# A change to a kernel

A Trainium2 kernel in raw Bass. Each change is traced through the code before it is run; then its result is given, and at the end why.

## The inputs

From the reference program:

~~~python
D_MODEL = 1024
BATCH = 1
SEQ = 1024
DEPTH = 1
D_MIX = D_MODEL
M_HEADS = 4
M_DH = 96
M_W = M_HEADS * M_DH
M_CHUNK = 64
M_CONV = 4
A_HEADS = 6
A_KV = 2
A_DH = 64
A_W = A_HEADS * A_DH
A_KVW = A_KV * A_DH
WINDOW = 128
S_HEADS = 4
S_DH = 64
S_W = S_HEADS * S_DH
S_BLOCK = 128
EPS = 1e-6
SPLITS = (M_W, M_W, M_HEADS, M_HEADS, M_W,
          A_W, A_KVW, A_KVW, A_W,
          S_W, S_W, S_W, S_W)
N_IN = int(sum(SPLITS))
OFFSETS = tuple(int(o) for o in np.cumsum(SPLITS)[:-1])
DEPTH_2 = 2
N_EVEN = (DEPTH_2 + 1) // 2
N_ODD = DEPTH_2 // 2
NSA_HEADS = 8
HEAD_DIM = 64
KV_GROUPS = 2
HEADS_PER_GROUP = NSA_HEADS // KV_GROUPS
N_BRANCH = 3
CMP_BLOCK = 32
CMP_STRIDE = 16
CMP_HIDDEN = 128
SEL_BLOCK = 64
SEL_TOPK = 8
WINDOW_2 = 512
Q_BLOCK = 128
FORCE_BONUS = 1e4
NEG = -1e30
POOL_WIDTH = D_MODEL // 2
POOL_WINDOWS = (2, 4, 8, 16)
POOL_GROUPS = len(POOL_WINDOWS)
POOL_GROUP_DIM = POOL_WIDTH // POOL_GROUPS
NSA_WIDTH = NSA_HEADS * HEAD_DIM
CONV_WIDTH = 31
def setup_inputs(seed=0):
    out = dict(first_inputs(seed))
    for name, value in second_inputs(seed + 1).items():
        if name != "x":
            out[name + "_2"] = value
    return out
def setup_inputs(seed=0):
    import zlib
    import numpy as np
    out = dict(_drawn_inputs(seed))
    spreads = {}
    factors = {'g_post': 2.948,
     'm_conv_b': 6.396,
     'm_b_i': 64.0,
     'm_norm_g': 4.623,
     'm_skip': 7.615,
     'a_sinks': 43.937,
     'cmp_pos_k_2': 29.645,
     'conv_b_pw1_2': 6.078,
     'conv_b_dw_2': 3.332,
     'conv_ln_b_2': 6.388,
     'conv_b_pw2_2': 3.951,
     'cmp_pos_v_2': 3.131}
    for name, (base, spread) in spreads.items():
        noise = np.random.default_rng([zlib.crc32(name.encode()), seed]).standard_normal(out[name].shape)
        drawn = base * np.exp(spread * noise) if base else spread * noise
        out[name] = __import__('jax').numpy.asarray(drawn.astype(out[name].dtype))
    for name, factor in factors.items():
        out[name] = (out[name] * factor).astype(out[name].dtype)
    return out
~~~

## The kernel

This version passes the check below. Parts that the changes do not touch are left out, as marked.

~~~python
import concourse.bass as bass
from concourse import mybir
from contextlib import ExitStack
F32 = mybir.dt.float32
F32R = mybir.dt.float32r
ALU = mybir.AluOpType
ACT = mybir.ActivationFunctionType
AX = mybir.AxisListType
P = 128
S = 1024
D = 1024
KC = D // P
TB = S // P
EPS = 1e-6
# ... lines 15 to 31 left out
FC = FF // P
# ... lines 33 to 35 left out
GC = 256
G_N = FF // GC
G_T = 3 * G_N
SLOT = KC * VGW
(V_C, V_BMOD, V_GPRE, V_GPOST, V_MIX, V_FFN, V_BPW1, V_BDW, V_LNG, V_LNB, V_BPW2) = (
    0, 8, 32, 40, 48, 64, 80, 96, 104, 112, 120)
# ... lines 42 to 44 left out
N_COLS = 448
# ... lines 46 to 49 left out
def build(nc, x, c, w_mod, b_mod, g_pre, g_post, w_in, m_conv_w, m_conv_b, m_wq, m_wk, m_b_i, m_b_f,
# ... lines 51 to 55 left out
    with ExitStack() as ctx:
# ... lines 57 to 59 left out
        def place(name, shape, offset, dtype=F32):
            size = 4
            for n in shape[1:]:
                size *= n
            assert offset + size <= ARENA, name
            return nc.alloc_sbuf_tensor_at(name, shape, dtype, offset=base + offset)
        def sem(name):
            return ctx.enter_context(nc.semaphore(name))
        A_RING = 4 * KC * S
        A_SC = A_RING + 4 * 2 * SLOT
        A_SMALL = A_SC + 4 * 4 * S
        A_MAIN = A_SMALL + 4352
        A_BIG = A_MAIN + 4 * KC * S
        A_DISTS = A_BIG + 4 * FC * S
        xt = place("xt", [P, KC, S], 0)
        qt = place("qt", [P, N_H, S], 0, F32R)
        ring = place("ring", [P, 2, SLOT], A_RING)
        ring_parts = place("ring_parts", [P, 2, SLOT], A_RING, F32R)
        sc = place("sc", [P, 4, S], A_SC)
        cols = place("cols", [P, N_COLS], A_SMALL)
        ident = place("ident", [P, P], A_SMALL + 1792)
        ones = place("ones", [P, P], A_SMALL + 2304)
        stat = place("stat", [P, 16, 4], A_SMALL + 2816)
        misc = place("misc", [P, 288], A_SMALL + 3072)
        ht = place("ht", [P, KC, S], A_MAIN)
        big = place("big", [P, FC * S], A_BIG)
        dists = place("dists", [P, S + 640], A_DISTS)
        tri = place("tri", [P, P], A_DISTS + 4 * (S + 640))
# ... lines 88 to 97 stand in the diff
        band = dists[:, S:S + 640]
        ps = ctx.enter_context(nc.psum_tensor("ps", [P, 4096], F32))
        def bank(b, n=1):
            return ps[:, 512 * b:512 * (b + n)]
        def part(a, shape=None, parts=P):
            n = 1
            for s_ in shape:
                n *= s_
            v = big[0:parts, a:a + n]
# ... lines 107 to 112 left out
        mod_at = [ring[:, 0, 0:3 * D], ring[:, 1, 0:3 * D], flat_ht[:, 4096:4096 + 3 * D], part(19456, (3 * D,)),
# ... lines 114 to 175 left out
        flat_sc = sc[:, :, :].rearrange("p a b -> p (a b)")
        tap_tiles = flat_sc[:, 0:3 * CONV_W * 32].rearrange("p (c t n) -> p c t n", c=3, t=CONV_W)
        stacked = flat_sc[:, 3 * CONV_W * 32:3 * CONV_W * 32 + 32]
# ... lines 179 to 184 stand in the diff
        s.w_used = sem("w_used")
        s.par_in = sem("par_in")
        s.x_in = sem("x_in")
# ... lines 188 to 202 left out
        s.rs_wide = sem("rs_wide")
        s.sum_done = sem("sum_done")
        s.h_mul = sem("h_mul")
# ... lines 206 to 211 stand in the diff
        s.m_ok = sem("m_ok")
        s.act_hi = sem("act_hi")
        s.act_ready = sem("act_ready")
# ... lines 215 to 222 left out
        s.g_out = sem("g_out")
# ... lines 224 to 226 left out
        s.gate_out = sem("gate_out")
        s.gate_free = sem("gate_free")
# ... lines 229 to 309 left out
        g_free = [sem("g_free0"), sem("g_free1")]
# ... lines 311 to 324 left out
        T_MIX = len(tiles)
        tiles += [1] * KC
        T_F = []
# ... lines 328 to 330 left out
        T_PW2 = len(tiles)
# ... lines 332 to 345 left out
        def raw_of(t):
            return ring[:, t % 2, 0:KC * P]
        def parts_of(t):
            return [ring_parts[:, t % 2, KC * P * (1 + p_):KC * P * (2 + p_)] for p_ in range(2)]
        def slot(t, parts=P):
            return ring[0:parts, t % 2, :]
        def tile_of(t, k, n):
# ... lines 353 to 359 stand in the diff
        J_IN = 0
        J_ATT = J_IN + 4 + 4
        J_OUT = J_ATT + 3 + 3 + 2 + 4
        J_NIN = J_OUT + 8
        J_MIX = J_NIN + 2 + 4 + 2 + 4 + 4
        J_PW2 = J_MIX + 8
# ... lines 366 to 369 left out
        def unit(kind, i, h, q, k, w, v, dist=None, slope=1.0, gate=None, g=0, first=True, last=True):
# ... lines 371 to 395 left out
        def nsa_table():
            units, banks, pieces, turns, rows = [], [0] * 4, 0, 0, 0
# ... lines 398 to 443 left out
        N_F, N_PW = (0, FC + KC), FC
        N_A = (0, FC)
        N_DOWN = (8, 8 + 8 * G_N)
# ... lines 447 to 453 stand in the diff
        def filling(f):
            c_, half = f // 2, slice(512 * (f % 2), 512 * (f % 2) + 512)
            o = 6 if f == 1 else 7 if f < 10 else 6 + f % 2
# ... lines 457 to 472 left out
        def _(sp):
# ... lines 474 to 483 left out
            def tile(t, *pairs):
                if t >= 2:
                    sp.wait_ge(*freed(t))
                else:
                    sp.wait_ge(s.mod_used, 5 + t)
                for dst, src in pairs:
                    load(dst, src, w_ready[t % 2])
# ... lines 491 to 526 left out
            for i in range(2):
                t = T_YM + i
                sp.wait_ge(s.g_out, J_ATT + 10 + i + 1)
# ... lines 530 to 535 left out
            for at, kind in enumerate(NIN_TILES):
# ... lines 537 to 546 left out
                elif kind == "q":
                    qt = tile_of(t, KC, 256).rearrange("p k (r two d) -> p k r two d", two=2, d=N_D)
                    tile(t, *[(qt[:, :, r_, two, :], nin_v[:, :, c0:c0 + 64]) for two in range(2) for r_ in range(2)
                              for c0 in (256 * two + 128 * i + 64 * r_,)])
                else:
                    tile(t, (tile_of(t, 16, P), (cmp_k_w1_2, cmp_v_w1_2)[i][0].rearrange("(i q) n -> q i n", q=P)))
# ... lines 553 to 557 left out
            for i in range(KC):
                t = T_MIX + i
                tile(t, (tile_of(t, KC, P), mo_v[:, :, P * i:P * i + P]))
            def ffn_tiles(l):
                gv = ffn_w_gate_2[l].rearrange("(k p) n -> p k n", p=P)
# ... lines 563 to 572 stand in the diff
                            t = t0 + 2 + 3 * r + j
                            sp.wait_ge(s.w_split, i * 6 + (W_S[l] + t - 1 - t0))
                            dst = tile_of(t, KC, GC) if j < 2 else tile_of(t, 2, D)
                            src = ((gv, uv)[j][:, :, bass.ds(i * (2 * GC) + GC * (r + 1), GC)] if j < 2
                                   else dv[:, bass.ds(i * 4 + 2 * r, 2), :])
                            load(dst, src, w_ready[t % 2])
                t = t0 + LAST
                tile(t, (tile_of(t, 2, D), dv[:, FC - 2:FC, :]))
# ... lines 581 to 588 left out
            for i in range(KC):
                t = T_PW2 + i
                if i < 2:
                    sp.wait_ge((s.gate_out, s.up_out)[i], N_PW + KC)
# ... lines 593 to 600 left out
        def _(pe):
# ... lines 602 to 604 left out
            def group(j):
                if j >= 2:
                    pe.wait_ge(g_free[j % 2], j // 2)
                return bank(2 * (j % 2), 2)
            def feature_chunk(j, w, kk, src, m, norm=None, between=None):
                o = group(j)
                for half in range(2):
                    if half and between is not None:
                        between()
                    for k in range(kk):
                        if norm is not None and half == 0:
                            pe.wait_ge(s.h_ok, H_OK[norm] + k + 1)
                        last = mm(o[0:m, 512 * half:512 * half + 512], w(k), src(k)[:, 512 * half:512 * half + 512],
                                  start=k == 0, stop=k == kk - 1)
                last.then_inc(s.g_out, 1)
            def used():
                pe.drain().then_inc(s.w_used, 1)
            def spread(n):
                pe.wait_ge(s.rs_made, n + 1)
                for t in range(TB):
                    last = mm(ps[:, 3072 + P * t:3072 + P * t + P], root_col[:, t:t + 1].to_broadcast([P, P]), ident[:, :],
                              start=True, stop=True)
                last.then_inc(s.rs_wide, 1)
            pe.wait_ge(s.const_ok, 2)
            pe.wait_ge(s.x_in, 32)
            for k in range(KC):
# ... lines 631 to 633 left out
                if k == 2:
                    pe.wait_ge(s.par_in, 16 * N_PAR)
                    for i, (n, o) in enumerate(((128, 0), (128, 128), (128, 256), (32, V_CW), (32, V_POS))):
                        last = pe.transpose(ps[:, o:o + n], sc[0:n, 3, P * i:P * i + P], ident[0:n, 0:n])
                    last.then_inc(s.par_up, 1)
                    spread(0)
# ... lines 640 to 643 left out
            def idle_products(count):
                for _ in range(count):
                    mm(ps[:, 2560:2560 + N_COLS], ones[:, :], cols[:, :], start=True, stop=True)
            def column_sums(n):
                pe.wait_ge(s.sq_used, 8 * n)
                for t in range(TB):
# ... lines 650 to 656 stand in the diff
                spread(n)
            pe.wait_ge(s.x_turned, KC)
            pe.wait_ge(s.mod_used, KC)
# ... lines 660 to 664 left out
            stage(pe, "loaded")
            hs = lambda k: ht[:, k, :]
            j = [J_IN]
            def wide(t, n, c0, m, count, norm=None):
                w = tile_of(t, KC, n)
                for i in range(count):
# ... lines 671 to 673 left out
            def tokens(t, n, c0, m, per, stride):
                w = tile_of(t, KC, n)
                for i in range(TB // per):
# ... lines 677 to 681 left out
                    last.then_inc(s.g_out, 1)
                    j[0] += 1
            def gates_turned():
                pe.wait_ge(g_free[0], (J_IN + 4) // 2 + 1)
# ... lines 686 to 700 left out
            def split_chunk(j_, t, m, norm=None, between=None):
                pe.wait_ge(s.w_split, splits(t))
                w, o = split_of(t, m), group(j_)
                order = [(half, k) for half in range(2) for k in range(KC)]
                if norm is not None:
                    order = [(half, k) for k in range(KC) for half in range(2)]
                for half, k in order:
                    if norm is not None and half == 0:
                        pe.wait_ge(s.h_ok, H_OK[norm] + k + 1)
# ... lines 710 to 714 left out
                last.then_inc(s.g_out, 1)
            def split_tokens(j_, pair, n, count):
                pe.wait_ge(s.big_split, count)
                hi, lo = (w.rearrange("p (k n) -> p k n", k=KC) for w in pair)
                for i in range(TB // 2):
# ... lines 720 to 725 left out
                    last.then_inc(s.g_out, 1)
# ... lines 727 to 753 left out
            def queries_keys(t):
# ... lines 755 to 757 left out
                else:
                    pe.wait_ge(s.qk_in, 32)
                    pe.wait_ge(s.cu_ok, M_H)
                    for j_ in range(2):
                        pe.wait_ge(g_free[j_], J_ATT // 2)
# ... lines 763 to 909 left out
            def compress(t, kv):
# ... lines 911 to 915 left out
                pe.wait_ge(g_free[(J_NIN + kv) % 2], (J_NIN + kv) // 2 + 1)
# ... lines 917 to 1016 left out
            stage(pe, "mixer_attended")
# ... lines 1018 to 1020 left out
            for g in range(4):
# ... lines 1022 to 1024 left out
                    o = 2048 + 1024 * (g % 2) + 512 * half
                    last = mm(ps[:, o:o + 512], wp[:, g, :], u[:, g, 16 + 512 * half:16 + 512 * half + 512],
                              start=True, stop=True)
# ... lines 1028 to 1059 stand in the diff
                q = 3 * group_ - 1 if group_ else 0
                n = N_F[l] + 2 * group_
                for kind in range(2):
                    t = T_F[l] + q + kind
                    pe.wait_ge(s.w_split, i * 6 + (W_S[l] + q + kind + 1))
                    hi, lo = (w_part[p_][:, t % 2, :].rearrange("p (k n) -> p k n", k=KC) for p_ in range(2))
                    if group_:
                        for m in range(2):
                            pe.wait_ge((s.gate_free, s.up_free)[kind], i * 4 + (n + m))
                            pe.wait_ge(s.down_free, i * 16 + (N_DOWN[l] + 8 * (group_ - 2) + 4 + 2 * kind + m + 1))
                    order = [(k, m, half) for m in range(2) for half in range(2) for k in range(KC)]
# ... lines 1071 to 1083 stand in the diff
                pe.wait_ge(s.act_ready, i * 4 + (N_A[l] + 2 * group_ + 2))
                t = T_F[l] + q
                hi, lo = (w_part[p_][:, t % 2, :].rearrange("p (k n) -> p k n", k=2) for p_ in range(2))
                for c_ in range(KC):
                    if after and c_ < 4:
                        pe.wait_ge((s.gate_free, s.up_free)[c_ // 2], i * 4 + (N_F[l] + 2 * group_ + 2 + c_ % 2 + 2))
                    else:
                        pe.wait_ge(s.down_free, i * 16 + (N_DOWN[l] + 8 * group_ + c_ - 3))
                    for half in range(2):
                        for k in range(2):
                            for p_, (wp_, rp_) in enumerate(PASSES):
                                last = split_mm(bank(2 * (c_ % 4) + half), p_, (hi, lo)[wp_][:, k, P * c_:P * c_ + P],
                                                act_part[rp_][:, group_ % 2, k, 512 * half:512 * half + 512],
                                                k == 0, k == 1)
                    last.then_inc(s.down_out, 1)
            def ffn(l, norm):
                gates_and_ups(l, 0, 0, norm)
                with nc.tensor.Fori(0, (G_N - 1) // 2) as i:
                    for r in range(2):
                        gates_and_ups(l, i, 1 + r)
                        downs(l, i, r, True)
                downs(l, 0, G_N - 1, False)
# ... lines 1106 to 1111 left out
            def tap_sums(c_, parity):
                n = PE_CONV[c_]
                for t in range(CONV_W):
                    plane, m = (t + parity) % 2, (t + parity) // 2
                    for i in range(4):
                        rows = slice(32 * i, 32 * i + 32)
                        j_ = t % 4
# ... lines 1119 to 1149 left out
            for p_ in range(KC // 2):
                pe.wait_ge(s.sq_used, 8 * 4 + 2 * p_ + 2)
                for t in range(TB):
                    last = mm(ps[:, 3072 + t:3073 + t], sc[:, 2 + p_ % 2, P * t:P * t + P], ones[:, 0:1],
                              start=p_ + t == 0, stop=p_ == KC // 2 - 1, skip_group_check=True)
# ... lines 1155 to 1162 stand in the diff
            def out_tile(t):
                if t >= 3:
                    pe.wait_ge(out_copied(t - 3), (t - 3) // 2 + 1)
                for k in range(KC):
                    last = mm(ps[:, 1024 * (t % 3) + P * k:1024 * (t % 3) + P * k + P], xt[:, k, P * t:P * t + P],
# ... lines 1168 to 1171 left out
            column_sums(7)
# ... lines 1173 to 1175 left out
        def _(a):
# ... lines 1177 to 1190 left out
            f(misc[:, 8:16], misc[:, 8:16], ACT.Silu).then_inc(s.c_act, 1)
# ... lines 1192 to 1221 left out
            def root(n, eps=EPS):
                if n == 5:
                    a.wait_ge(s.ln_sum, KC // 2)
                else:
                    a.wait_ge(s.sum_done, n - (n > 5))
                f(root_sum, ps[:, 3072:3072 + TB], ACT.Sqrt, bias=eps, scale=1.0 / D).then_inc(s.rs_ready, 1)
# ... lines 1228 to 1231 left out
            f(root_sum, misc[:, 264:272], ACT.Sqrt, bias=EPS, scale=1.0 / D).then_inc(s.rs_ready, 1)
            for k in range(KC):
                b = 2 + 2 * (k % 2)
                a.wait_ge(s.tr_done, k + 1)
                f(xt[:, k, :], bank(b, 2), ACT.Copy).then_inc(s.x_turned, 1)
            stage(a, "loaded")
            a.dma_start(x_kept, xt[:, :, :]).then_inc(s.x_spilled, 16)
            def high(t, n=KC * P):
                a.wait_ge(w_ready[t % 2], arrives[t])
                f(parts_of(t)[0][:, 0:n], raw_of(t)[:, 0:n], ACT.Copy).then_inc(s.w_hi, 1)
            high(T_MU, KC * M_D)
            for k in range(KC):
                a.wait_ge(s.h_mul, k + 1)
                f(hin[0][:, k, :], xr[:, k, :], ACT.Copy).then_inc(s.h_hi, 1)
            a.wait_ge(s.mvg_in, 16)
            f(mvg[0], mvg_raw, ACT.Copy).then_inc(s.big_hi, 1)
            high(T_MU + 1, KC * M_D)
            def copy_out(j, jobs):
                for outs, m, per, stride, pieces, funcs, scale in jobs:
                    a.wait_ge(s.g_out, j + 1)
# ... lines 1252 to 1260 left out
                    last.then_inc(g_free[j % 2], 1)
# ... lines 1262 to 1265 left out
            def silu(h):
                a.wait_ge(s.conv_done, h + 1)
                f(cu[:, h, :], cu[:, h, :], ACT.Silu, bias=cols[0:M_D, V_CB + h:V_CB + h + 1]).then_inc(s.cu_ok, 1)
            copied = [0]
            def fill_copies(upto):
                while copied[0] < upto // 8:
# ... lines 1272 to 1274 left out
                    f(z, bank(o)[0:m, :], ACT.Copy).then_inc(s.fill_free, 1)
# ... lines 1276 to 1311 left out
            def queries_keys(t):
# ... lines 1313 to 1315 left out
                f(mq[:, t % 2, :], ps[0:M_D, 512:1024], ACT.Copy, scale=M_D ** -0.5).then_inc(s.qk_copied, 1)
                f(mkt(t), ps[0:M_D, 1024:1536], ACT.Copy).then_inc(s.qk_copied, 1)
            queries_keys(0)
            fill_copies(FILLED(-1))
            for t in range(TB):
# ... lines 1321 to 1326 left out
                f(intra, ps[:, 2560:2560 + 388], ACT.Copy).then_inc(s.mintra, 1)
# ... lines 1328 to 1335 left out
            f(mst[:, 3], mst[:, 2], ACT.Sqrt, bias=EPS, scale=1.0 / M_D).then_inc(s.ms_root, 1)
# ... lines 1337 to 1343 left out
            f(av_part[0], av_raw, ACT.Copy).then_inc(s.big_hi, 1)
# ... lines 1345 to 1357 left out
            def copy_pt(n, un):
# ... lines 1359 to 1363 left out
                f(sc[0:e, 2 + n % 2, 0:P * blocks], ps[0:e, 2048:2048 + P * blocks], ACT.Copy).then_inc(s.pt_copied, 1)
            def first_copies(kind, i):
                for f_ in range(ym_at(kind, i) // M_H, ym_at(kind, i + 1) // M_H):
                    a.wait_ge(s.ym_out, f_ + 1)
                    f(ht[:, f_ // 2, 512 * (f_ % 2):512 * (f_ % 2) + 512], bank(ym_bank(f_)), ACT.Copy)\
                        .then_inc(s.ym_copied, 1)
            def soft_attention(units, n0):
                N = len(units)
                for i in range(N + LAG):
                    if i < N:
# ... lines 1374 to 1378 left out
                        f(row, row, ACT.Exp, bias=r[:, 0:1], scale=-1.0, accum_out=r[:, 1:2]).then_inc(s.exp_done, 1)
# ... lines 1380 to 1403 left out
            a.dma_start(xt[:, :, :], x_kept).then_inc(s.x_back, 16)
            for k in range(KC):
                j = J_OUT + k
                a.wait_ge(g_free[j % 2], j // 2 + 1)
# ... lines 1408 to 1413 left out
            a.dma_start(x_kept, xt[:, :, :]).then_inc(s.x_spilled, 16)
            root(2)
            stage(a, "x_1")
            def queries(j, i):
                a.wait_ge(s.g_out, j + 1)
# ... lines 1419 to 1421 left out
                f(qt[0:64, i, :], src[0:64, :], ACT.Copy, scale=N_D ** -0.5 / n_slope(i)).then_inc(s.q_high, 1)
                f(qt[64:128, 4 + i, :], src[64:128, :], ACT.Copy, scale=N_D ** -0.5 / n_slope(i + 4)).then_inc(s.q_high, 1)
            def keys(j, br):
                a.wait_ge(s.g_out, j + 1)
# ... lines 1426 to 1437 left out
            for kv, pairs in enumerate((pairs_k, pairs_v)):
                j = J_NIN + kv
                a.wait_ge(s.g_out, j + 1)
# ... lines 1441 to 1445 left out
                last.then_inc(g_free[j % 2], 1)
# ... lines 1447 to 1458 left out
            def n_exps(un):
# ... lines 1460 to 1466 left out
                else:
                    row = ht[:, 4 + un.row % 4, 0:un.w]
                    f(row, row, ACT.Exp, bias=r[:, 0:1], scale=-1.0).then_inc(s.n_exp, 1)
            def n_copies(un):
                for m, (_, blocks) in enumerate(un.pieces):
                    t, p_ = un.turn + m, un.piece + m
                    a.wait_ge(s.n_turned, t + 1)
                    if p_ >= 4:
                        a.wait_ge(s.n_summed, p_ - 3)
                    f(pt[:, 512 * (p_ % 4):512 * (p_ % 4) + P * blocks],
                      ps[:, 2048 + 512 * (t % 2):2048 + 512 * (t % 2) + P * blocks], ACT.Copy).then_inc(s.n_copied, 1)
            for step in range(N_NSA + 6):
                if step < N_NSA:
                    n_exps(nsa_units[step])
                if step == N_NSA:
                    a.dma_start(xt[:, :, :], x_kept).then_inc(s.x_back, 16)
                if 0 <= step - 2 < N_NSA:
                    n_copies(nsa_units[step - 2])
                if step - 6 in nsa_last:
# ... lines 1486 to 1488 left out
                    f(no[:, :, P * NSA_ORDER[i]:P * NSA_ORDER[i] + P],
                      bank(4 + t % 2).rearrange("p (c t) -> p c t", c=4), ACT.Copy).then_inc(s.n_copied, 1)
            stage(a, "mixer_attended")
            def norm_high(norm, k):
                a.wait_ge(s.h_mul, H_MUL[norm] + k + 1)
                f(h_part[0][:, k, :], sc[:, k % 2, :], ACT.Copy).then_inc(s.h_hi, 1)
            for k in range(4):
                f(h_part[0][:, k, :], no[:, k, :], ACT.Copy).then_inc(s.m_hi, 1)
            for g in range(4):
                a.wait_ge(s.pool_mm, g + 1)
                f(h_part[0][:, 4 + g, :], ps[:, 2048 + 1024 * (g % 2):3072 + 1024 * (g % 2)], ACT.Copy,
# ... lines 1500 to 1528 stand in the diff
                        gates(l, i, 1 + r)
                for k in range(KC):
                    a.wait_ge(s.down_free, N_DOWN[l] + 8 * (G_N - 1) + k + 1)
                    square(norm + 1, k, xt)
                root(norm + 1)
            a.nop().then_inc(s.gate_free, 1)
            ffn(0, 3)
            stage(a, "x_3")
            high(T_PW1)
            for k in range(KC):
                norm_high(4, k)
                if k == 0:
                    high(T_PW1 + 1)
            for n in range(KC):
                a.wait_ge(s.gate_out, N_PW + n + 1)
# ... lines 1544 to 1546 left out
                f(sg, bank(0, 2), ACT.Sigmoid, bias=cols[:, V_BPW1 + 8 + n:V_BPW1 + 9 + n]).then_inc(s.gate_free, 1)
# ... lines 1548 to 1550 left out
            for c_, n in enumerate(PE_CONV):
# ... lines 1552 to 1558 left out
                for turn, parity in enumerate((1, 0)):
                    a.wait_ge(s.fold_out, 2 * c_ + turn + 1)
                    f(zc[:, n, parity, :], bank(4 * parity), ACT.Identity,
                      bias=cols[:, V_BDW + n:V_BDW + n + 1]).then_inc(s.zc_ok_pe, 1)
# ... lines 1563 to 1568 left out
            high(T_PW2)
            high(T_PW2 + 1)
            root(5, LN_EPS)
            for k in range(KC):
                a.wait_ge(s.h_mul, H_MUL[5] + k + 1)
                shift, gain = cols[:, V_LNB + k:V_LNB + k + 1], cols[:, V_LNG + k:V_LNG + k + 1]
                f(planes(h_part[0][:, k, :]), zc[:, k], ACT.Silu, bias=shift, scale=gain)
# ... lines 1576 to 1583 stand in the diff
                a.wait_ge(s.ft_done, t + 1)
                f(ht[:, t, :], bank(2 * (t % 3), 2), ACT.Copy, scale=root_col[:, t:t + 1]).then_inc(s.out_even, 1)
        @block.vector
        def _(v):
            tt, ts, stt = v.tensor_tensor, v.tensor_scalar, v.scalar_tensor_tensor
            mul, add, sub, mx = ALU.mult, ALU.add, ALU.subtract, ALU.max
# ... lines 1590 to 1601 left out
            def sum_square(n, k):
                if k == 0:
                    return
                v.wait_ge(s.sq_ready, 8 * (n - 1) + k + 1)
                if k == 1:
                    tt(sc[:, 2, :], sc[:, 0, :], sc[:, 1, :], add).then_inc(s.sq_used, 2)
                else:
                    v.wait_ge(s.sq_used, 8 * (n - 1) + k)
                    tt(sc[:, 2, :], sc[:, 2, :], sc[:, k % 2, :], add).then_inc(s.sq_used, 1)
            def added_and_squared(n, put):
                for k in range(KC + 1):
                    if k < KC:
                        put(k)
                    if k >= 1:
                        sum_square(n, k - 1)
            def root(n):
                v.wait_ge(s.rs_ready, n + 1)
                v.reciprocal(root_col, root_sum).then_inc(s.rs_made, 1)
                if 0 < n < 7:
                    v.wait_ge(s.rs_wide, n + 1)
            def weighed(k):
# ... lines 1623 to 1626 left out
                else:
                    v.wait_ge(s.mod_used, k)
                    stt(mod_sum, mod_at[k], misc[:, 8 + k:9 + k], mod_sum, mul, add).then_inc(s.mod_used, 1)
# ... lines 1630 to 1634 left out
            v.tensor_copy(cols[:, :], ps[:, 0:N_COLS]).then_inc(s.cols_ok, 1)
# ... lines 1636 to 1657 left out
            def scaled(src, g0, dst, gains=cols, made=s.h_ok):
                for k in range(KC):
                    stt(dst[:, k, :], src[:, k, :], gains[:, g0 + k:g0 + k + 1], bank(6, 2), mul, mul).then_inc(made, 1)
            stage(v, "loaded")
            def low(t, n=KC * P):
                v.wait_ge(s.w_hi, splits(t))
                hi, lo = parts_of(t)
                tt(lo[:, 0:n], raw_of(t)[:, 0:n], hi[:, 0:n].bitcast(F32), sub).then_inc(s.w_split, 1)
            low(T_MU, KC * M_D)
            for k in range(KC + 1):
                if k < KC:
                    ts(xr[:, k, :], xr[:, k, :], misc[:, 40 + k:41 + k], misc[:, 16 + k:17 + k], mul, add).then_inc(s.h_mul, 1)
                if k >= 1:
                    v.wait_ge(s.h_hi, k)
                    tt(hin[1][:, k - 1, :], xr[:, k - 1, :], hin[0][:, k - 1, :].bitcast(F32), sub).then_inc(s.h_ok, 1)
            gate_columns()
            v.wait_ge(s.big_hi, 1)
            tt(mvg[1], mvg_raw, mvg[0].bitcast(F32), sub).then_inc(s.big_split, 1)
# ... lines 1676 to 1683 left out
            def convolved(h):
                jm = J_IN + (h + 4 if h else 0)
                v.wait_ge(g_free[jm % 2], jm // 2 + 1)
# ... lines 1687 to 1784 left out
            tt(av_part[1], av_raw, av_part[0].bitcast(F32), sub).then_inc(s.big_split, 1)
# ... lines 1786 to 1854 left out
            def second_parts(k):
                j = J_OUT + k
                v.wait_ge(s.g_out, j + 1)
                tt(ht[:, k, :], bank(2 * (j % 2), 2), ht[:, k, :], add).then_inc(g_free[j % 2], 1)
# ... lines 1859 to 1862 left out
            def first_added(k):
                chain(stt(ht[:, k, :], ht[:, k, :], misc[:, 48 + k:49 + k], bank(6, 2), mul, mul))
                tt(xt[:, k, :], xt[:, k, :], ht[:, k, :], add).then_inc(s.x_add, 1)
# ... lines 1866 to 1871 left out
            def queries_low(j, i):
# ... lines 1873 to 1876 left out
                stt(qt[0:64, 4 + i, :], src[64:128, :], N_D ** -0.5 / n_slope(i + 4), qt[64:128, 4 + i, :].bitcast(F32),
                    mul, sub).then_inc(g_free[j % 2], 1)
            def keys_low(j, br, count):
                src = bank(2 * (j % 2), 2)
                v.wait_ge(s.k_high, count)
# ... lines 1882 to 1886 left out
                ins.then_inc(g_free[j % 2], 1)
# ... lines 1888 to 1895 left out
            for g in range(2):
# ... lines 1897 to 1899 left out
                tt(kc[:, 2 + g, 0:N_CMP], src, kc[:, g, 0:N_CMP].bitcast(F32), sub).then_inc(s.cmp_copied, 1)
# ... lines 1901 to 1977 left out
            stage(v, "mixer_attended")
            for k in range(4):
                v.wait_ge(s.m_hi, k + 1)
                tt(h_part[1][:, k, :], no[:, k, :], h_part[0][:, k, :].bitcast(F32), sub).then_inc(s.m_ok, 1)
            for g in range(4):
                v.wait_ge(s.m_hi, 5 + g)
                stt(h_part[1][:, 4 + g, :], ps[:, 2048 + 1024 * (g % 2):3072 + 1024 * (g % 2)],
# ... lines 1985 to 2015 stand in the diff
                    v.wait_ge(s.up_free, i * 4 + (n + 2))
                    v.tensor_copy(hi, row).then_inc(s.act_hi, 1)
                    v.wait_ge(s.act_hi, i * 4 + (c_ + 1))
                    tt(lo, row, hi.bitcast(F32), sub).then_inc(s.act_ready, 1)
            def add_down(l, i, group_, k):
                v.wait_ge(s.down_out, i * 16 + (N_DOWN[l] - 8 + 8 * group_ + k + 1))
                v.wait_ge(s.down_free, i * 16 + (N_DOWN[l] + 8 * (group_ - 1) + k + 1))
                tt(xt[:, k, :], bank(2 * (k % 4), 2), xt[:, k, :], add).then_inc(s.down_free, 1)
            def middle(l, i, group_, add_before=True):
                q = 3 * group_ - 1
                if add_before:
                    split_tile(l, i, q)
# ... lines 2028 to 2034 stand in the diff
                for k in range(KC + 1):
                    if k < KC:
                        if k >= 2:
                            v.wait_ge(s.h_ok, H_OK[norm] + k - 1)
                        stt(sc[:, k % 2, :], xt[:, k, :], cols[:, gain + k:gain + k + 1], bank(6, 2), mul, mul)\
                            .then_inc(s.h_mul, 1)
                    if k >= 1:
# ... lines 2042 to 2053 stand in the diff
                middle(l, 0, 2)
                if l == 1:
                    for k in range(KC):
                        ins = ts(gain_diag[:, k, :], ident[:, :], cols[:, V_FINAL + k:V_FINAL + k + 1], None, mul)
                    ins.then_inc(s.gain_ok, 1)
                with nc.vector.Fori(0, (G_N - 3) // 2) as i:
                    for r in range(2):
                        middle(l, i, 3 + r)
                split_tile(l, 0, LAST)
                for k in range(KC):
# ... lines 2064 to 2070 stand in the diff
            low(T_PW1 + 1)
            v.wait_ge(s.h_ok, H_OK[4] + 8)
            pair = cols[:, V_WDW:V_WDW + 16 * N_ODD].rearrange("p (m two n) -> p m two n", two=2, n=KC)
            tt(sum_taps[:, 0:N_ODD, :], pair[:, :, 0, :], pair[:, :, 1, :], add)
            v.tensor_copy(sum_taps[:, N_ODD, :], cols[:, V_WDW + 16 * N_ODD:V_WDW + 16 * N_ODD + KC])
            chain(v.tensor_reduce(stacked, ident[:, :].rearrange("p (i b) -> p b i", i=4), AX.X, add))
            for c_, n in enumerate(PE_CONV):
                ins = tt(tap_tiles[:, c_], stacked.unsqueeze(1).to_broadcast([P, CONV_W, 32]),
                         cols[:, V_WDW + n:V_WDW + 8 * CONV_W:8].unsqueeze(2).to_broadcast([P, CONV_W, 32]), mul)
# ... lines 2080 to 2082 left out
            tap = lambda t, n: cols[:, V_WDW + 8 * t + n:V_WDW + 8 * t + n + 1]
            def gated(n):
                v.wait_ge(s.up_out, N_PW + n + 1)
                v.wait_ge(s.gate_free, N_PW + n + 2)
# ... lines 2087 to 2142 left out
            def squares_added(p_):
                v.wait_ge(s.sq_ready, 8 * 4 + 2 * p_ + 2)
                if p_ >= 2:
                    v.wait_ge(s.ln_sum, p_ - 1)
                tt(sc[:, 2 + p_ % 2, :], sc[:, 0, :], sc[:, 1, :], add).then_inc(s.sq_used, 2)
            for k in range(KC):
                stt(zc[:, k], planes(bank(2, 2)), -1.0 / D, zc[:, k], mul, add).then_inc(s.xc_done, 1)
# ... lines 2150 to 2152 left out
            low(T_PW2)
            low(T_PW2 + 1)
            root(5)
            for k in range(KC + 1):
                if k < KC:
                    tt(zc[:, k], zc[:, k], planes(bank(6, 2)), mul).then_inc(s.h_mul, 1)
                if k >= 1:
                    v.wait_ge(s.h_hi, H_HI[5] + k)
                    tt(h_part[1][:, k - 1, :], sc[:, (k - 1) % 2, :], h_part[0][:, k - 1, :].bitcast(F32), sub)\
                        .then_inc(s.h_ok, 1)
            def put_biased(k, src):
# ... lines 2164 to 2172 stand in the diff
                ts(ht[:, t, :], bank(2 * (t % 3), 2), root_col[:, t:t + 1], None, mul).then_inc(s.out_odd, 1)
        @block.gpsimd
        def _(g):
# ... lines 2176 to 2245 left out
                chain(g.tensor_tensor(src[:, 16:16 + w], src[:, 16:16 + w], tw, ALU.mult))
                chain(g.tensor_scalar(src[:, 16:16 + S], src[:, 16:16 + S], 1.0 / w, 1.0, ALU.mult, ALU.mult))
                chain(g.tensor_tensor(u[:, gi_, 16:16 + S], src[:, 16:16 + S], u[:, gi_, 16:16 + S], ALU.subtract))
# ... lines 2249 to 2258 stand in the diff
        "mix_w_out_2", "conv_w_pw1_2", "conv_b_pw1_2", "conv_w_dw_2", "conv_b_dw_2", "conv_ln_g_2", "conv_ln_b_2",
        "conv_w_pw2_2", "conv_b_pw2_2", "ffn_w_gate_2", "ffn_w_up_2", "ffn_w_down_2", "final_norm_2"]
_OUTS = [((1, S, D), "float32")]
def kernel(**inputs):
# ... lines 2263 to 2272 left out
    for i, (shape, dtype) in enumerate(_OUTS):
# ... lines 2274 to 2278 left out
~~~

## The check

Each version is built for the chip and then run in the instruction-level simulator with its race detector on. The run must end, and the outputs must be finite and agree with the reference within bounds. A version can fail by a data race, a semaphore race, a deadlock, NaN or inf, wrong values, a read of memory that it has not written, or a refusal by the build. The simulator fills memory that was never written with NaN and refuses most reads of bytes that still belong to an earlier tile. The race detector takes semaphore waits and drains, with what follows from them, as order. Queue order serves between TensorE's matmuls and transposes, except in the row-tile case below; on another engine it does not order a compute instruction's write after an earlier compute instruction's read, whatever the distance. It also counts as data races, when nothing orders them, two engines on one PSUM bank and 32-partition quadrant, reads included; two matmuls from different row tiles of one tiling mode into one bank and quadrant; and two Pool instructions in which different Q7 cores both read or both write the same 16 partitions, the cores being counted from each operand's start partition. A wait on an engine's compute instruction covers its earlier compute instructions. Most reads of SBUF or PSUM bytes last written under another tensor's name are refused, padding included.

## Change 1, to the kernel above

~~~diff
--- before.py
+++ after.py
@@ -88,10 +88,11 @@
         kt = place("kt", [P, 8, S], A_BIG, F32R)
         kc = place("kc", [P, 4, 64], A_BIG + 4 * 22240, F32R)
         h_part = [place("h_" + part_, [P, KC, S], A_MAIN + 32768 * p_, F32R) for p_, part_ in enumerate(("high", "low"))]
-        w_part = [place("w_" + part_, [P, 2, KC * GC], A_MAIN + 65536 + 16384 * p_, F32R)
+        w_part = [place("w_" + part_, [P, 2, KC * GC], A_MAIN + 32768 * p_, F32R)
                   for p_, part_ in enumerate(("high", "low"))]
-        act_part = [place("act_" + part_, [P, 2, 2, S], A_MAIN + 98304 + 16384 * p_, F32R)
+        act_part = [place("act_" + part_, [P, 2, 2, S], A_MAIN + 16384 + 32768 * p_, F32R)
                     for p_, part_ in enumerate(("high", "low"))]
+        f_part = [place("f_" + part_, [P, KC, S], A_MAIN + 65536 + 32768 * p_, F32R) for p_, part_ in enumerate(("high", "low"))]
         PASSES = ((0, 0), (1, 0), (0, 1))
         swa_bias = dists[:, 0:256 * A_H]
         causal = dists[:, 0:S]
@@ -179,6 +180,7 @@
         quarter_sums = [part(17648 + 512 * i, (512,)) for i in range(7)] + [dists[:, 0:512]]
         sg = part(16624, (S,))
         later = part(21616, (HALF - 1,))
+        root_row = ring[:, 1, KC * GC:KC * GC + S]
         gain_diag = ring[:, 0, KC * GC:KC * GC + D].rearrange("p (k n) -> p k n", k=KC)
         sum_taps = part(22144, (N_EVEN, KC))
         s = Signals()
@@ -206,6 +208,10 @@
         s.h_hi = sem("h_hi")
         s.h_ok = sem("h_ok")
         s.x_add = sem("x_add")
+        s.parts_free = sem("parts_free")
+        s.root_kept = sem("root_kept")
+        s.gate_act = sem("gate_act")
+        s.gate_rooted = sem("gate_rooted")
         s.w_hi = sem("w_hi")
         s.w_split = sem("w_split")
         s.m_hi = sem("m_hi")
@@ -353,7 +359,7 @@
             return slot(t)[:, 0:k * n].rearrange("p (k n) -> p k n", k=k)
         win_v = w_in[0].rearrange("(k p) n -> p k n", p=P)
         nin_v = nsa_w_in_2[0].rearrange("(k p) n -> p k n", p=P)
-        STAGES = ("loaded attention_in attended y_1 x_1 mixer_in mixer_attended mixer_turned x_2 x_3 x_4").split()
+        STAGES = ("loaded attention_in attended y_1 x_1 mixer_in mixer_attended mixer_turned x_3").split()
         def stage(eng, name):
             eng.drain().then_inc(s.stage_end, 1)
             eng.wait_ge(s.stage_end, 4 * (STAGES.index(name) + 1))
@@ -447,7 +453,7 @@
         LAST = 1 + 3 * (G_N - 1) + 1
         W_S = [splits(t0 - 1) for t0 in T_F]
         PE_CONV = (KC - 3, KC - 2, KC - 1)
-        H_MUL = {0: 0, 3: 8, 4: 16, 5: 24, 6: 32}
+        H_MUL = {0: 0, 4: 8, 5: 16}
         H_HI = {0: 0, 3: 8, 4: 16, 5: 24, 6: 32}
         H_OK = {0: 0, 2: 8, 3: 16, 4: 24, 5: 32, 6: 40, 7: 48}
         FILLS = 2 * (M_H + 3 + 2)
@@ -563,10 +569,9 @@
                 uv = ffn_w_up_2[l].rearrange("(k p) n -> p k n", p=P)
                 dv = ffn_w_down_2[l].rearrange("(k p) n -> p k n", p=P)
                 t0 = T_F[l]
-                for m in range(2):
+                for m, view in enumerate((gv, uv)):
                     sp.wait_ge(s.g_out, (J_MIX, J_PW2)[l] + 7 + m)
-                tile(t0, (tile_of(t0, KC, GC), gv[:, :, 0:GC]))
-                tile(t0 + 1, (tile_of(t0 + 1, KC, GC), uv[:, :, 0:GC]))
+                    tile(t0 + m, (tile_of(t0 + m, KC, GC), view[:, :, 0:GC]))
                 with nc.sync.Fori(0, (G_N - 1) // 2) as i:
                     for r in range(2):
                         for j in range(3):
@@ -650,7 +655,7 @@
                     last = mm(ps[:, 3072 + t:3073 + t], sc[:, 2, P * t:P * t + P], ones[:, 0:1], start=True, stop=True)
                 last.then_inc(s.sum_done, 1)
             def norm_sum(n):
-                if n in (1, 3, 6):
+                if n == 1:
                     pe.wait_ge(s.sq_ready, 8 * (n - 1) + 7)
                     idle_products(4)
                 column_sums(n)
@@ -1028,32 +1033,35 @@
                 last.then_inc(s.pool_mm, 1)
             used()
             stage(pe, "mixer_turned")
-            def split_passes(t, banks, ready=None, count=0):
+            def split_passes(t, banks, ready=None, count=0, freeing=False):
                 pe.wait_ge(s.w_split, splits(t))
                 hi, lo = (w.rearrange("p (k n) -> p k n", k=KC) for w in parts_of(t))
                 order = [(k, half) for half in range(2) for k in range(KC)]
                 if ready is not None:
                     order = [(k, half) for k in range(KC) for half in range(2)]
+                if freeing:
+                    s_ = 2 * ((t + 1) % 2)
+                    order = [(k, half) for k in (s_, s_ + 1, 2 - s_, 3 - s_, 4, 5, 6, 7) for half in range(2)]
                 for k, half in order:
                     if ready is not None and half == 0:
                         pe.wait_ge(ready, count + k + 1)
                     for p_, (wp_, rp_) in enumerate(PASSES):
                         last = mm(bank(banks + half), (hi, lo)[wp_][:, k, :],
                                   h_part[rp_][:, k, 512 * half:512 * half + 512],
-                                  start=k == 0 and p_ == 0, stop=k == KC - 1 and p_ == 2)
+                                  start=k == order[0][0] and p_ == 0, stop=k == KC - 1 and p_ == 2)
+                    if freeing and half and k in (1, 3):
+                        last.then_inc(s.parts_free, 1)
                 return last
             def product(t0, j0, ready, count):
                 for i in range(KC):
                     j = j0 + i
                     pe.wait_ge(g_free[j % 2], j // 2)
-                    split_passes(t0 + i, 2 * (j % 2), None if i else ready, count).then_inc(s.g_out, 1)
+                    split_passes(t0 + i, 2 * (j % 2), None if i else ready, count, i == KC - 1).then_inc(s.g_out, 1)
             def two_kinds(kind, n):
                 o_sem, f_sem = ((s.gate_out, s.gate_free), (s.up_out, s.up_free))[kind]
                 pe.wait_ge(f_sem, N_PW + n + 1)
                 split_passes(T_PW1 + 2 * n + kind, 2 * kind, None if n + kind else s.h_ok, H_OK[4]).then_inc(o_sem, 1)
             product(T_MIX, J_MIX, s.m_ok, 0)
-            norm_sum(3)
-            stage(pe, "x_2")
             def split_mm(o, part_, w, rows, start, stop):
                 return mm(o, w, rows, start=start and part_ == 0, stop=stop and part_ == 2)
             def gates_and_ups(l, i, group_, norm=None):
@@ -1071,13 +1079,23 @@
                     if norm is not None and kind == 0:
                         order = [(k, m, half) for k in range(KC) for m in range(2) for half in range(2)]
                     for k, m, half in order:
-                        if norm is not None and kind == 0 and m + half == 0:
-                            pe.wait_ge(s.h_ok, H_OK[norm] + k + 1)
+                        if norm is not None and kind == 0 and half == 0:
+                            if m == 0:
+                                pe.wait_ge(s.h_ok, H_OK[norm] + k + 1)
+                            if k == 0:
+                                j_ = (J_MIX, J_PW2)[l] + 6 + m
+                                pe.wait_ge(g_free[j_ % 2], j_ // 2 + 1)
+                            if k == 5 and m == 0:
+                                column_sums(norm)
+                        if norm is not None and kind == 1 and m == 1 and half + k == 0:
+                            pe.wait_ge(s.root_kept, l + 1)
                         for p_, (wp_, rp_) in enumerate(PASSES):
                             last = split_mm(bank(4 * kind + 2 * m + half), p_, (hi, lo)[wp_][:, k, P * m:P * m + P],
-                                            h_part[rp_][:, k, 512 * half:512 * half + 512], k == 0, k == KC - 1)
+                                            f_part[rp_][:, k, 512 * half:512 * half + 512], k == 0, k == KC - 1)
                         if k == KC - 1 and half == 1:
                             last.then_inc((s.gate_out, s.up_out)[kind], 1)
+                    if norm is not None and kind == 0:
+                        spread(norm)
             def downs(l, i, group_, after):
                 q = 3 * group_ + 4 if group_ < G_N - 1 else LAST
                 pe.wait_ge(s.w_split, i * 6 + (W_S[l] + q + 1))
@@ -1155,8 +1173,6 @@
                 last.then_inc(s.ln_sum, 1)
             spread(5)
             product(T_PW2, J_PW2, s.h_ok, H_OK[5])
-            norm_sum(6)
-            stage(pe, "x_4")
             ffn(1, 6)
             pe.wait_ge(s.gain_ok, 1)
             pe.wait_ge(s.down_free, N_DOWN[1] + 8 * G_N)
@@ -1500,29 +1516,25 @@
                   scale=cols[:, V_PS + g:V_PS + g + 1]).then_inc(s.m_hi, 1)
             a.wait_ge(s.m_ok, 8)
             stage(a, "mixer_turned")
-            def product_squares(n, t0, j0):
+            def product_squares(n, t0, j0, gain):
                 for k in range(KC):
                     j = j0 + k
                     if k < KC - 2:
                         a.wait_ge(s.g_out, j + 1)
                         high(t0 + k + 2)
                     a.wait_ge(g_free[j % 2], j // 2 + 1)
+                    f(f_part[0][:, k, :], xt[:, k, :], ACT.Copy, scale=cols[:, gain + k:gain + k + 1]).then_inc(s.h_hi, 1)
                     square(n, k, xt)
                 root(n)
             high(T_MIX)
             high(T_MIX + 1)
-            product_squares(3, T_MIX, J_MIX)
-            stage(a, "x_2")
+            product_squares(3, T_MIX, J_MIX, V_FFN)
             def gates(l, i, group_):
                 for m in range(2):
                     n = N_F[l] + 2 * group_ + m
-                    a.wait_ge(s.gate_out, i * 4 + (n + 1))
-                    if group_:
-                        a.wait_ge(s.act_ready, i * 4 + (N_A[l] + 2 * group_ + m - 1))
-                    f(sc[:, m, :], bank(2 * m, 2), ACT.Silu).then_inc(s.gate_free, 1)
+                    a.wait_ge(s.gate_free, i * 4 + (n + 2))
+                    f(sc[:, m, :], sc[:, m, :], ACT.Silu).then_inc(s.gate_act, 1)
             def ffn(l, norm):
-                for k in range(KC):
-                    norm_high(norm, k)
                 gates(l, 0, 0)
                 with nc.scalar.Fori(0, (G_N - 1) // 2) as i:
                     for r in range(2):
@@ -1576,8 +1588,7 @@
                 if k >= 2:
                     a.wait_ge(s.h_ok, H_OK[5] + k - 1)
                 f(planes(sc[:, k % 2, :]), zc[:, k], ACT.Silu, bias=shift, scale=gain).then_inc(s.h_hi, 1)
-            product_squares(6, T_PW2, J_PW2)
-            stage(a, "x_4")
+            product_squares(6, T_PW2, J_PW2, V_FFN + 8)
             ffn(1, 6)
             a.wait_ge(s.rs_made, 8)
             for t in range(0, TB, 2):
@@ -1985,31 +1996,46 @@
                     cols[:, V_PS + g:V_PS + g + 1], h_part[0][:, 4 + g, :].bitcast(F32), mul, sub).then_inc(s.m_ok, 1)
             stage(v, "mixer_turned")
             v.wait_ge(s.x_back, 32)
-            def add_product(t0, j0, put_one, norm):
-                def put(k):
+            def add_product(t0, j0, put_one, norm, l, gain):
+                def scaled_low(k):
+                    v.wait_ge(s.h_hi, H_HI[norm] + k + 1)
+                    stt(f_part[1][:, k, :], xt[:, k, :], cols[:, gain + k:gain + k + 1], f_part[0][:, k, :].bitcast(F32),
+                        mul, sub).then_inc(s.h_ok, 1)
+                for k in range(KC):
                     j = j0 + k
+                    if k == KC - 1:
+                        split_tile(l, 0, 0, 2 * l + 1)
                     v.wait_ge(s.g_out, j + 1)
                     if k < KC - 2:
                         low(t0 + k + 2)
                     put_one(k, bank(2 * (j % 2), 2)).then_inc(g_free[j % 2], 1)
-                added_and_squared(norm, put)
-                root(norm)
-            low(T_MIX)
-            low(T_MIX + 1)
-            add_product(T_MIX, J_MIX, lambda k, src: tt(xt[:, k, :], src, xt[:, k, :], add), 3)
-            stage(v, "x_2")
-            def split_tile(l, i, q):
+                    if k >= 1:
+                        sum_square(norm, k - 1)
+                    v.wait_ge(g_free[j % 2], j // 2 + 1)
+                    scaled_low(k)
+                sum_square(norm, KC - 1)
+            def split_tile(l, i, q, parts=None):
                 t = T_F[l] + q
+                if parts is not None:
+                    v.wait_ge(s.parts_free, parts)
                 v.wait_ge(w_ready[t % 2], i * 48 + arrives[t])
                 raw = slot(t)[:, 0:KC * GC]
                 v.tensor_copy(w_part[0][:, t % 2, :], raw).then_inc(s.w_hi, 1)
                 v.wait_ge(s.w_hi, i * 6 + (W_S[l] + q + 1))
                 tt(w_part[1][:, t % 2, :], raw, w_part[0][:, t % 2, :].bitcast(F32), sub).then_inc(s.w_split, 1)
+            def gates_scaled(l, i, group_):
+                for m in range(2):
+                    v.wait_ge(s.gate_out, i * 4 + (N_F[l] + 2 * group_ + m + 1))
+                    tt(sc[:, m, :], bank(2 * m, 2), root_row, mul).then_inc(s.gate_free, 1)
             def hidden(l, i, group_):
+                for m in range(2):
+                    c_ = N_A[l] + 2 * group_ + m
+                    v.wait_ge(s.gate_act, i * 4 + (c_ + 1))
+                    tt(sc[:, m, :], sc[:, m, :], root_row, mul).then_inc(s.gate_rooted, 1)
                 for m in range(2):
                     n, c_ = N_F[l] + 2 * group_ + m, N_A[l] + 2 * group_ + m
                     v.wait_ge(s.up_out, i * 4 + (n + 1))
-                    v.wait_ge(s.gate_free, i * 4 + (n + 2))
+                    v.wait_ge(s.gate_rooted, i * 4 + (c_ + 1))
                     row = sc[:, 2 + m, :]
                     hi, lo = (act_part[p_][:, group_ % 2, m, :] for p_ in range(2))
                     tt(row, bank(4 + 2 * m, 2), sc[:, m, :], mul).then_inc(s.up_free, 1)
@@ -2028,7 +2054,7 @@
                     for k in range(KC):
                         add_down(l, i, group_ - 2, k)
                 split_tile(l, i, q + 1)
-                v.wait_ge(s.gate_out, i * 4 + (N_F[l] + 2 * group_ + 2))
+                gates_scaled(l, i, group_)
                 split_tile(l, i, q + 2)
                 hidden(l, i, group_)
             def normed(norm, gain):
@@ -2042,12 +2068,12 @@
                         v.wait_ge(s.h_hi, H_HI[norm] + k)
                         tt(h_part[1][:, k - 1, :], sc[:, (k - 1) % 2, :], h_part[0][:, k - 1, :].bitcast(F32), sub)\
                             .then_inc(s.h_ok, 1)
-            def ffn(l, norm, gain):
-                t0 = T_F[l]
-                split_tile(l, 0, 0)
-                normed(norm, gain)
-                split_tile(l, 0, 1)
-                v.wait_ge(s.gate_out, N_F[l] + 2)
+            def ffn(l, norm):
+                split_tile(l, 0, 1, 2 * l + 2)
+                root(norm)
+                v.tensor_copy(root_row, bank(6, 2)).then_inc(s.root_kept, 1)
+                v.wait_ge(s.root_kept, l + 1)
+                gates_scaled(l, 0, 0)
                 split_tile(l, 0, 2)
                 hidden(l, 0, 0)
                 middle(l, 0, 1, add_before=False)
@@ -2064,7 +2090,10 @@
                     add_down(l, 0, G_N - 2, k)
                 added_and_squared(norm + 1, lambda k: add_down(l, 0, G_N - 1, k))
                 root(norm + 1)
-            ffn(0, 3, V_FFN)
+            low(T_MIX)
+            low(T_MIX + 1)
+            add_product(T_MIX, J_MIX, lambda k, src: tt(xt[:, k, :], src, xt[:, k, :], add), 3, 0, V_FFN)
+            ffn(0, 3)
             stage(v, "x_3")
             low(T_PW1)
             normed(4, V_MIX + 8)
@@ -2164,9 +2193,8 @@
                 back = xt[:, k, :].rearrange("p (m two) -> p two m", two=2)
                 return stt(back, src.rearrange("p (two m) -> p two m", two=2), cols[:, V_BPW2 + k:V_BPW2 + k + 1], back,
                            add, add)
-            add_product(T_PW2, J_PW2, put_biased, 6)
-            stage(v, "x_4")
-            ffn(1, 6, V_FFN + 8)
+            add_product(T_PW2, J_PW2, put_biased, 6, 1, V_FFN + 8)
+            ffn(1, 6)
             v.wait_ge(s.rs_made, 8)
             for t in range(1, TB, 2):
                 v.wait_ge(s.ft_done, t + 1)
@@ -2249,10 +2277,8 @@
             g.nop().then_inc(s.pool_d, 1)
             stage(g, "mixer_attended")
             stage(g, "mixer_turned")
-            stage(g, "x_2")
             stage(g, "x_3")
             g.memset(zp[:, :, :, 0:HALF - 512], 0.0).then_inc(s.pad_ok, 1)
-            stage(g, "x_4")
 _INS = ["x", "c", "w_mod", "b_mod", "g_pre", "g_post", "w_in", "m_conv_w", "m_conv_b", "m_wq", "m_wk", "m_b_i", "m_b_f",
         "m_norm_g", "m_skip", "a_sinks", "w_out", "mix_norm_2", "ffn_norm_2", "nsa_w_in_2", "cmp_pos_k_2",
         "cmp_pos_v_2", "cmp_k_w1_2", "cmp_k_w2_2", "cmp_v_w1_2", "cmp_v_w2_2", "pool_w_2", "pool_scale_2",
~~~

### Trace

**Step 1. Hunks in order.**
- Placement: `w_part` moves to A_MAIN + 32768p, `act_part` to A_MAIN + 16384 + 32768p. New `f_part` sits at A_MAIN + 65536 + 32768p.
- `root_row` is new: ring slot 1, elements 2048..3071.
- New semaphores: `parts_free`, `root_kept`, `gate_act`, `gate_rooted`.
- Stages x_2 and x_4 are removed. `H_MUL` is renumbered.
- SP: the first two FFN tiles are loaded after separate `g_out` waits.
- PE: `norm_sum` loses its cases 3 and 6. `split_passes` gains `freeing`. `gates_and_ups` reads `f_part` and runs `column_sums` and `spread` inside group 0.
- ACT: `product_squares` writes `f_part[0]`. `gates` applies Silu in place on `sc`, waits on `gate_free` and increments `gate_act`.
- DVE: `add_product` makes `f_part[1]`. `split_tile` takes `parts`. `gates_scaled` increments `gate_free`. `hidden` multiplies by `root_row`. `ffn` is reordered.
- Pool: two stage calls go.

**Step 2. Space and overlap.** `root_row` needs a slot of at least 2048 + 1024 = 3072 elements, and `ring[:, 1, 0:3 * D]` already uses that many. `big` ends at A_MAIN + 32768 + 4096·FC. If FC is 22 (`sum_taps` starts at 22144), dists begin at 122880 and tri ends at 130048, all relative to A_MAIN. `f_part` low ends at 131072, 1024 bytes above the end of tri. With SLOT = 3072, A_MAIN is 32768 + 24576 + 16384 + 4352 = 78080 and `f_part` ends at 209152, which is below about 208 KiB. ARENA, base and VGW are in left-out lines.

**Step 3. Does moving `w_part` onto `h_part` overwrite live data?** A `w_part` slot is 8192 bytes, which is two h chunks: slot 0 covers chunks 0,1 and slot 1 covers chunks 2,3. For the last product tile t, `s_ = 2 * ((t + 1) % 2)`. With T_F even the order is 0,1,2,3,4..7, with increments after k=1 and k=3. With T_F odd it is 2,3,0,1,4..7, with increments after k=3 and k=1. The first increment therefore frees exactly the slot of T_F. `start=k == order[0][0]` and stop at k=7 both fit. `split_tile(l, 0, 0, 2 * l + 1)` waits for 1 and 3, and the next call waits for 2 and 4. `act_part` covers chunks 4..7 and is written only after DVE has waited for `g_out` of product 7. This placement holds.

**Step 4. Can `split_tile` at k=7 deadlock?** It needs product 7 to start. That requires `low(t0 + 7)` and `put_one` of k=5, both earlier on DVE. It also needs tile T_F, which SP loads after `g_out` J+7, meaning product 6 is done. `freed` is left out. No printed wait closes a cycle. The ACT increments of `w_hi` precede `low(t0+7)`, so the counts do not mix.

**Step 5. `add_product` against `product_squares`, k = 0, 4, 7.** DVE writes xt[k] and increments `g_free`. ACT then copies into `f_part[0]`, increments `h_hi` and squares. DVE sums square k-1, waits on its own `g_free`, waits for `h_hi` ≥ H_HI+k+1, and writes `f_part[1]`. H_HI is 8 for norm 3 and 32 for norm 6, and eight increments each fit. `H_MUL` 0, 8, 16 matches xr, `normed(4)` and the conv norm.

**Step 6. PE group 0 banks.** J_MIX is 44 and J_PW2 is 52, both even. m=0 uses banks 0,1 and waits for j=J+6; m=1 uses banks 2,3 and waits for J+7. `column_sums` writes bank 6, and ACT reads it while PE stays in banks 0..3. `spread` waits for `rs_made`, which follows that read. `sum_done` is 3 for norm 3 and 5 for norm 6, as `n - (n > 5)` asks. DVE copies banks 6,7 into `root_row`. Kind 1 with m=0 uses banks 4,5, and m=1 waits for `root_kept`. No bank is shared at one time.

**Step 7. Removed `act_ready` wait on ACT.** It ordered the rewrite of `row = sc[:, 2 + m, :]` after `tt(lo, row, ...)` of the previous group. Is there still an order? Between `hidden(g-1)` and `hidden(g)`, `split_tile` waits for its own `w_hi`, and a wait on that copy covers the earlier DVE `tt`. `sc[:, m]` is covered too, by the `up_free` waits in `hidden`. This suspicion falls away.

**Step 8. Arithmetic.** The gate is silu(raw·r), and the result is multiplied by r and then by the raw up product, which equals silu(g)·u after the norm. `gate_act` counts c_+1, two per group and 4 per trip of i, as waited.

**Step 9. Who increments `gate_free` now?** Before, the ACT nop and the ACT gates both did, on one queue. Now there are two engines: `a.nop().then_inc(s.gate_free, 1)` on ACT, after `product_squares` and its root(3), and `tt(sc[:, m, :], bank(2 * m, 2), root_row, mul).then_inc(s.gate_free, 1)` on DVE.

Is the nop ordered before the first two DVE increments v1 and v2? DVE waits for `rs_ready` 4, `rs_wide`, `root_kept` and `gate_out`. `rs_ready` is incremented by root(3), which stands before the nop, so a wait on it does not cover the nop. Stage x_2, which both engines used to pass, is gone, and the nop stood after it anyway. Nothing orders the nop against v1 and v2.

**Step 10. Does a wait depend on this?** In layer 0, PE at i=0, group 1, m=0 waits for `gate_free` ≥ 0 + (2 + 0) = 2. Beforehand it waits for `w_split` W_S+3, from `split_tile(l, 0, 2)`. DVE issues that after `gates_scaled` and before `hidden`, the first DVE wait on an ACT instruction later than the nop (`gate_act`). So both v1 and v2 may have fired while the nop is unordered. The value 2 can be met by nop + v1 or by v1 + v2. The data stays safe, since v1 is in both sets, but different increments can meet the wait.

The ACT wait for 2 has the nop ahead of it in its own program. The wait for 3 needs all three, because v3 comes after `hidden`, which waits for `gate_act`. In layer 1 the nop is far behind, past stage x_3.

**Step 11. Remaining places.** The final squares write sc[0/1] after `down_free` waits that cover DVE's reads. `root_row` does not overlap the 2048-element FFN tiles or `gain_diag` in slot 0. The next h writes come after the x_3 drains.

**Step 12. Weighing.** Data order, banks and counts hold in the printed lines. The one defect found is the two-engine `gate_free` count in layer 0: the nop is unordered with v1 and v2, and PE's wait for 2 is ambiguous. The check counts that as a semaphore race, although timing makes the nop fire early. The likely forecast is a semaphore race, with a pass possible if the detector accepts the count as it happened.

Verdict before the run: it fails with a semaphore race (chance of passing: 37 in 100).

### Result

The version passed the check. It also gave the right result on a Trainium2 chip.

## Why change 1 passed

A near version failed with a data race:

~~~text
RaceCondition: Single-core race (core 0)
WRITE(w_high_67) without proper synchronization with prior op READ(h_high_65) which is PE instruction #4931, but this WRITE is only synchronized with PE instructions through #4929.
Prior Instruction I-6716 :  PE Matmult out=[dt.float32@ps_set+1024:[[4096, 128], [1, 512]]] in=[dt.float32r@h_high_65_set+2048:[[8192, 128], [1, 512]], dt.float32r@ring_parts_52_set+2304:[[6272, 128], [1, 128]]] start_tensor_calc=False stop_tensor_calc=False tile_size=(128, 128) tile_position=(0, 0) 
[cut]
~~~

From that version to this one:

~~~diff
--- before.py
+++ after.py
@@ -1038,6 +1038,9 @@
                 hi, lo = (w.rearrange("p (k n) -> p k n", k=KC) for w in parts_of(t))
                 order = [(k, half) for half in range(2) for k in range(KC)]
-                if ready is not None or freeing:
+                if ready is not None:
                     order = [(k, half) for k in range(KC) for half in range(2)]
+                if freeing:
+                    s_ = 2 * ((t + 1) % 2)
+                    order = [(k, half) for k in (s_, s_ + 1, 2 - s_, 3 - s_, 4, 5, 6, 7) for half in range(2)]
                 for k, half in order:
                     if ready is not None and half == 0:
@@ -1046,5 +1049,5 @@
                         last = mm(bank(banks + half), (hi, lo)[wp_][:, k, :],
                                   h_part[rp_][:, k, 512 * half:512 * half + 512],
-                                  start=k == 0 and p_ == 0, stop=k == KC - 1 and p_ == 2)
+                                  start=k == order[0][0] and p_ == 0, stop=k == KC - 1 and p_ == 2)
                     if freeing and half and k in (1, 3):
                         last.then_inc(s.parts_free, 1)
~~~

The easiest place to break is the new overlap of `w_part` with `h_part`. One `w_part` slot is 2048 elements, so slot 0 covers chunks 0 and 1 of `h_part` and slot 1 covers chunks 2 and 3. `split_tile(l, 0, 0, 2 * l + 1)` overwrites one slot while the last product is still reading. The first `parts_free` increment must therefore follow the reads of that slot's chunks. `s_ = 2 * ((t + 1) % 2)` starts the order with exactly those two chunks.

The near version always ran 0, 1, 2, 3. Its message names PE #4931, which reads `h_high` at offset 2048, chunk 2, half 0. The rows of 6272 give a SLOT of 3136. The `ring_parts` offset 2304 is then slot 0, low part, chunk 2, so t is even and the next tile takes slot 1. #4929 is the last pass of chunk 1, which carried the increment, and #4931 is the second pass of chunk 2. The write of `w_high` could meet reads of chunks 2 and 3.

Here the even t runs 2, 3, 0, 1, and `start=k == order[0][0]` moves the start flag along. The deciding rule is the check's: a wait on an engine's compute instruction covers its earlier compute instructions, and later ones stay uncovered. The message shows it. The chip result is a separate run, and it was right.

The trace in hindsight. Step 9 is true: nothing orders the nop against the first two DVE increments. The end of step 10 and step 12 went wrong. They took the unordered `a.nop().then_inc(s.gate_free, 1)` beside the DVE increments as enough for an ambiguous wait and a semaphore race. Step 10 itself had the facts that guarantee the value for the wait for 2. PE first waits on `w_split` for `split_tile(l, 0, 2)`, which stands behind `gates_scaled(l, 0, 0)` on DVE. A wait on an engine's compute instruction covers its earlier compute instructions, so both DVE increments are done and the count is at least 2 before that wait is reached, with or without the nop. The waits for 3 need all three, since the next DVE increment follows `gate_act`. It was assumed that any second set reaching the value counts as a race. An increment that the wait did not count races only when it is ordered neither after the wait nor after the increments that the wait counted. The run reported none. If the nop and the first DVE increment are the ones counted, the second DVE increment is ordered after the first, but no printed line orders it after the nop, and the `w_split` cover places it before the wait, so the reason is not settled here.

Step 2 used a SLOT of 3072. The message's row gives 3136, so A_MAIN is 78592 and `f_part` ends at 209664, still below about 208 KiB. The space still holds. Step 3 had the parity right.

To carry over. When a split buffer is laid over operands still being read, match each freeing increment to the exact chunks the next slot covers, for both slot parities. Before calling a mixed-engine semaphore count a race, check whether the increments that the waiter's earlier waits already cover reach the value by themselves, and if not, whether each increment that the wait did not count is ordered after the wait or after the increments that it counted.
